# A change to a kernel

A Trainium2 kernel in Tile. Each change is traced through the code before it is run; then its result is given, and at the end why.

## The inputs

From the reference program:

~~~python
D_MODEL = 1024
BATCH = 1
SEQ = 256
DEPTH = 2
DEC_BATCH = 8
DEC_SEQ = 16
PAST_LEN = 128
CHUNK = 64
N_EVEN = (DEPTH + 1) // 2
N_ODD = DEPTH // 2
SC_WIDTH = D_MODEL // 2
SC_CONV = 3
FOX_HEADS = 8
HEAD_DIM = 64
FOX_WIDTH = FOX_HEADS * HEAD_DIM
Q_BLOCK = 128
EVEN_IN = 3 * SC_WIDTH + 3 * FOX_WIDTH + FOX_HEADS
FORGET_BIAS_INIT = 3.0
D_INNER = 2 * D_MODEL
SSM_HEAD_DIM = 64
SSM_HEADS = D_INNER // SSM_HEAD_DIM
SSM_GROUPS = 4
D_STATE = 128
SSM_CONV = 4
CONV_DIM = D_INNER + 2 * SSM_GROUPS * D_STATE
ODD_IN = D_INNER + CONV_DIM + SSM_HEADS
D_FF = 2816
FFN_CONV = 3
EPS = 1e-6
RESID_SCALE = (2 * DEPTH) ** -0.5
kernel_name = 'hybrid_stream_shortconv_fox_ssd_convffn'
~~~

The reference program's inputs, by name, type and shape:

~~~text
x_prompt: float32 [1, 256, 1024]
x_sample: float32 [8, 16, 1024]
cache_fox_k: float32 [1, 8, 128, 8, 64]
cache_fox_v: float32 [1, 8, 128, 8, 64]
cache_fox_logf: float32 [1, 8, 128, 8]
state_sconv: float32 [1, 8, 2, 512]
state_ssm_conv: float32 [1, 8, 3, 3072]
state_ssm: float32 [1, 8, 32, 64, 128]
state_ffn_conv: float32 [2, 8, 2, 2816]
norm_mix: float32 [2, 1024]
norm_ffn: float32 [2, 1024]
w_in_even: float32 [1, 1024, 3080]
conv_a_w: float32 [1, 3, 512]
q_norm: float32 [1, 64]
k_norm: float32 [1, 64]
b_forget: float32 [1, 8]
w_out_even: float32 [1, 1024, 1024]
w_in_odd: float32 [1, 1024, 5152]
ssm_conv_w: float32 [1, 4, 3072]
ssm_conv_b: float32 [1, 3072]
dt_bias: float32 [1, 32]
a_log: float32 [1, 32]
d_skip: float32 [1, 32]
ssm_norm: float32 [1, 2048]
w_out_odd: float32 [1, 2048, 1024]
w_up: float32 [2, 1024, 5632]
ffn_conv_w: float32 [2, 3, 2816]
ffn_conv_b: float32 [2, 2816]
w_down: float32 [2, 2816, 1024]
~~~

## The kernel

This version passes the check below. Parts that the changes do not touch are left out, as marked.

~~~python
from contextlib import ExitStack
import numpy as np
import concourse.bacc as bacc
import concourse.bass as bass
import concourse.tile as tile
from concourse import mybir
from concourse.bass_utils import run_bass_kernel_spmd
F32 = mybir.dt.float32
F32R = mybir.dt.float32r
I32 = mybir.dt.int32
AF = mybir.ActivationFunctionType
ALU = mybir.AluOpType
AX = mybir.AxisListType
PSUM = bass.MemoryType.PSUM
P = 128
NT = 384
KT = 8
NB, LB = 8, 16
NF = 22
# ... lines 20 to 26 stand in the diff
for _n, _w in _COLS:
# ... lines 28 to 34 stand in the diff
    NCST += _w
def _constants():
    c = np.zeros((P, NCST), np.float32)
    i = np.arange(P)
    k, q = i[:, None], i[None, :]
    same = (k // LB) == (q // LB)
    def put(name, a):
        o, w = CCOL[name]
        c[: a.shape[0], o:o + w] = a
    put("ident", np.eye(P))
    put("T", k <= q)
    put("Ts", (k <= q) & same)
    put("U", k > q)
    put("Us", (k > q) & same)
    put("Tj", (i % LB)[:, None] <= np.arange(LB)[None, :])
# ... lines 50 to 57 stand in the diff
    return np.asarray(v).reshape(-1, P).T
def _pack(x):
    x = {k: np.asarray(v) for k, v in x.items()}
    a = {}
    tok = np.concatenate([x["x_prompt"][0], x["x_sample"].reshape(NB * LB, -1)], 0)
    a["x"] = tok.T.reshape(KT, P, NT)
    blocks = []
    def fm(w, cols, kts=None):
        n = w.shape[0] // P
        for c in cols:
            for kt in (range(n) if kts is None else kts):
                blocks.append(w[kt * P:(kt + 1) * P, c:c + P])
    def tm(w, c):
        for kt in range(w.shape[0] // P):
            blocks.append(w[kt * P:(kt + 1) * P, c:c + 512])
# ... lines 73 to 99 left out
    w = np.concatenate(blocks, 1)
    a["w"] = w.reshape(P, -1, RC).transpose(1, 0, 2)
    def small(w):
        return w.reshape(KT, P, -1).transpose(1, 0, 2).reshape(P, -1)
    a["wsm"] = np.concatenate([small(x["w_in_even"][0][:, 3072:]), small(x["w_in_odd"][0][:, 5120:])], 1)
    prm = np.zeros((P, NPRM), np.float32)
    def put(name, arr, off=0):
        o = COL[name] + off
        prm[:, o:o + arr.shape[1]] = arr
    for l in range(2):
        put("g_mix", _cols(x["norm_mix"][l]), 8 * l)
        put("g_ffn", _cols(x["norm_ffn"][l]), 8 * l)
        for t in range(3):
            put("cvf", _cols(x["ffn_conv_w"][l, t]), (3 * l + t) * NF)
        put("cvfb", _cols(x["ffn_conv_b"][l]), l * NF)
    for t in range(3):
        put("cva", _cols(x["conv_a_w"][0, t]), 4 * t)
    for t in range(4):
        put("cvs", _cols(x["ssm_conv_w"][0, t]), 24 * t)
    put("cvsb", _cols(x["ssm_conv_b"][0]))
    put("qg", np.tile(x["q_norm"][0], 2)[:, None])
    def row(v):
        return np.broadcast_to(np.asarray(v)[None, :], (P, len(v)))
    put("bf", row(x["b_forget"][0]))
    put("dtb", row(x["dt_bias"][0]))
    put("alog", row(x["a_log"][0]))
    put("dsk", row(x["d_skip"][0]))
    a["prm"] = prm
    a["cst"] = _constants()
    a["krow"] = row(np.tile(x["k_norm"][0], 8))
# ... lines 130 to 135 left out
    a["st_ffn"] = np.stack([state(x["state_ffn_conv"][l], NF) for l in range(2)])
    ck = x["cache_fox_k"][0].reshape(NB, P, 4, P)
    a["kc"] = ck.transpose(0, 3, 2, 1)
    a["vc"] = x["cache_fox_v"][0].reshape(NB, P, 512)
    a["lfc"] = x["cache_fox_logf"][0].transpose(2, 0, 1)
    a["h0"] = x["state_ssm"][0].reshape(NB, 4, 512, P).transpose(0, 1, 3, 2)
    return {k: np.ascontiguousarray(v) for k, v in a.items()}
_OUT = {
    "o_y": (KT, P, NT), "o_k": (3, P, 512), "o_v": (3, P, 512), "o_lf": (P, 3, 8),
    "o_sc": (P, 4, 18), "o_sm": (P, 24, 27), "o_ff": (2, P, NF, 18),
    "o_hp": (4, P, 512), "o_hs": (NB, 4, P, 512),
}
def _unpack(r):
    tok = r["o_y"].reshape(1024, NT).T
    y_p, y_s = tok[:256].reshape(1, 256, 1024), tok[256:].reshape(NB, LB, 1024)
    def split(t, n):
        t = t.reshape(NT, 8, n)
        return t[:256].reshape(1, 1, 256, 8, n), t[256:].reshape(1, NB, LB, 8, n)
# ... lines 154 to 157 left out
    def conv(t, w):
        f = t.transpose(1, 0, 2).reshape(-1, 9 * w)
        return f[:, :w].T[None], f[:, w:].reshape(-1, NB, w).transpose(1, 2, 0)
    psc, ssc = conv(r["o_sc"], 2)
    psm, ssm = conv(r["o_sm"], 3)
    pf, sf = zip(*[conv(r["o_ff"][l], 2) for l in range(2)])
    hp = r["o_hp"].transpose(0, 2, 1).reshape(1, 1, 32, 64, P)
    hs = r["o_hs"].transpose(0, 1, 3, 2).reshape(1, NB, 32, 64, P)
    out = (y_p, y_s, pk, pv, plf, psc[None], psm[None], hp, np.stack(pf),
           sk, sv, slf, ssc[None], ssm[None], hs, np.stack(sf))
    return tuple(np.ascontiguousarray(o) for o in out)
def build(nc, tc, d, stop=None):
# ... lines 170 to 176 stand in the diff
    aux = ctx.enter_context(tc.tile_pool(name="aux", bufs=4, space=PSUM))
    def pmm(name):
        return mm.tile([P, 512], F32, tag="mm", name=name)
    def paux(name):
        return aux.tile([P, 512], F32, tag="aux", name=name)
    X = cp.tile([P, KT, NT], F32, name="X")
    prm = cp.tile([P, NPRM], F32, name="prm")
    cst = cp.tile([P, NCST], F32, name="cst")
    nc.sync.dma_start(out=prm, in_=d["prm"])
    for kt in range(KT):
        nc.sync.dma_start(out=X[:, kt, :], in_=d["x"][kt])
    nc.scalar.dma_start(out=cst, in_=d["cst"])
    def C(name, n=P):
        o, w = CCOL[name]
        return cst[:n, o:o + w]
    def prc(name, i):
        o = COL[name] + i
        return prm[:, o:o + 1]
    def prr(name, n):
        return prm[:, COL[name]:COL[name] + n]
    ident = C("ident")
    identR = cp.tile([P, P], F32R, name="identR")
    V.tensor_copy(identR, ident)
    causR = cp.tile([P, P], F32R, name="causR")
# ... lines 201 to 206 stand in the diff
    acc = cp.tile([P, NT], F32, name="acc")
    def f32(ap):
        return ap.bitcast(F32)
    def tt(out, a, b, op, eng=None):
        (eng or V).tensor_tensor(out=out, in0=a, in1=b, op=op)
    def stt(out, a, s, b, op0, op1):
        V.scalar_tensor_tensor(out=out, in0=a, scalar=s, in1=b, op0=op0, op1=op1)
    def act(out, a, f, **kw):
        S.activation(out, a, f, **kw)
    def rsqrt(out, x, n, tag):
        yi = tiny.tile([P, n], I32, tag=tag + "i", name=tag + "i")
        V.tensor_scalar(out=yi, in0=x.bitcast(I32), scalar1=1, scalar2=None, op0=ALU.logical_shift_right)
        ym = tiny.tile([P, n], I32, tag=tag + "m", name=tag + "m")
        V.tensor_scalar(out=ym, in0=yi, scalar1=-1.0, scalar2=float(0x5F3759DF), op0=ALU.mult, op1=ALU.add)
        y = f32(ym[:, :])
        for i in range(3):
            a = tiny.tile([P, n], F32, tag=tag + "a", name=tag + "a")
            tt(a, y, y, ALU.mult)
            b = tiny.tile([P, n], F32, tag=tag + "b", name=tag + "b")
            stt(b, a, -0.5, x, ALU.mult, ALU.mult)
            o = out if i == 2 else tiny.tile([P, n], F32, tag=tag + "o", name=tag + "o")
            stt(o, b, 1.5, y, ALU.add, ALU.mult)
            y = o
    def log1pexp(x, n):
        def t(tag, bufs=1):
            return tiny.tile([P, n], F32, tag="l" + tag, name="l" + tag, bufs=bufs)
# ... lines 233 to 237 left out
        V.tensor_scalar_add(den, u, 2.0)
        rz = t("r")
        V.reciprocal(rz, den)
# ... lines 241 to 245 left out
        V.tensor_scalar_mul(p, z2, 1.0 / 17.0)
        for c in (15.0, 13.0, 11.0, 9.0, 7.0, 5.0, 3.0):
            p2 = t("p", 2)
            stt(p2, p, 1.0 / c, z2, ALU.add, ALU.mult)
            p = p2
        w = t("u")
        stt(w, p, 1.0, z, ALU.add, ALU.mult)
        return w
    class Weights:
        def __init__(self):
            self.tiles, self.made, self.raw, self.pos = {}, 0, None, 0
            self.total = d["w"].shape[0] * (RC // WC)
        def make(self):
# ... lines 259 to 262 left out
            h = t % (RC // WC)
            if h == 0:
                self.raw = wraw.tile([P, RC], F32, tag="raw", name="raw")
                nc.sync.dma_start(out=self.raw, in_=d["w"][t // (RC // WC)])
            src = self.raw[:, h * WC:(h + 1) * WC]
# ... lines 268 to 282 left out
        T.matmul(out, lhsT=ah, rhs=bh, start=start, stop=False)
        T.matmul(out, lhsT=ah, rhs=bl, start=False, stop=False)
        T.matmul(out, lhsT=al, rhs=bh, start=False, stop=stop)
    def fm_group(ps, mh, ml, kts, start=True, stop=True):
        kts = list(kts)
        for i, kt in enumerate(kts):
            wh, wl = W.take()
            three(ps[:, :NT], wh, wl, mh[:, kt, :], ml[:, kt, :],
                  start and i == 0, stop and i == len(kts) - 1)
    def tm_group(name):
        ps = [pmm(f"{name}{b}") for b in range(3)]
        for kt in range(KT):
            wh, wl = W.take(512)
            for b in range(3):
                o = slice(b * P, (b + 1) * P)
                three(ps[b], Hh[:, kt, o], Hl[:, kt, o], wh, wl, kt == 0, kt == KT - 1)
        return ps
    wsm = wraw.tile([P, RC], F32, tag="raw", name="wsm")[:, 0:320]
    nc.scalar.dma_start(out=wsm, in_=d["wsm"])
    wsh = cp.tile([P, 320], F32R, name="wsh")
    wsl = cp.tile([P, 320], F32R, name="wsl")
    act(wsh, wsm, AF.Copy)
    tt(wsl, wsm, f32(wsh[:, :]), ALU.subtract)
    def small_group(off, n, name, pool):
        ps = paux(name)
        for kt in range(KT):
            c = slice(off + kt * n, off + (kt + 1) * n)
            three(ps[:n, :NT], wsh[:, c], wsl[:, c], Hh[:, kt, :], Hl[:, kt, :], kt == 0, kt == KT - 1)
        t = pool.tile([P, NT], F32, tag="sq", name=name + "s", bufs=2)
        act(t[:n, :], ps[:n, :NT], AF.Copy)
        ps = paux(name + "t")
        for b in range(3):
            T.transpose(ps[:, b * n:(b + 1) * n], t[:n, b * P:(b + 1) * P], ident[:n, :n])
        return ps
    def norm_tile(kt, gain, layer, pool):
        g = prc(gain, 8 * layer + kt)
        act(Hh[:, kt, :], X[:, kt, :], AF.Copy, scale=g)
        stt(Hl[:, kt, :], X[:, kt, :], g, f32(Hh[:, kt, :]), ALU.mult, ALU.subtract)
        if kt == 0:
            act(acc, X[:, kt, :], AF.Square)
        else:
            sq = pool.tile([P, NT], F32, tag="sq", name="sq", bufs=2)
            act(sq, X[:, kt, :], AF.Square)
            tt(acc, acc, sq, ALU.add)
    def norm_factor(pool, square=False):
        ps = paux("ss")
        for b in range(3):
            T.matmul(ps[:, b:b + 1], lhsT=acc[:, b * P:(b + 1) * P], rhs=C("ones")[:, 0:1], start=True, stop=True)
        v = tiny.tile([P, 3], F32, tag="v", name="v")
        V.tensor_scalar(out=v, in0=ps[:, 0:3], scalar1=1.0 / 1024, scalar2=EPS, op0=ALU.mult, op1=ALU.add)
        r = tiny.tile([P, 3], F32, tag="r", name="r")
        rsqrt(r[:, :], v[:, :], 3, "rq")
        D = pool.tile([P, NT], F32, tag="sq", name="D", bufs=2)
        for b in range(3):
            V.tensor_scalar_mul(D[:, b * P:(b + 1) * P], ident, r[:, b:b + 1])
        ps2 = paux("Rp")
        T.matmul(ps2[:, :NT], lhsT=C("ones")[:, :P], rhs=D, start=True, stop=True)
        act(R, ps2[:, :NT], AF.Copy)
        return r
    def residual(mt, ps):
        tt(X[:, mt, :], X[:, mt, :], ps[:, :NT], ALU.add)
    def tok_s(ap):
        return ap.rearrange("p (b t) -> p b t", t=LB)
    def padded(t, w):
        return t[:, 0:w + 256], t[:, w + 256:w + 256 + NB * (LB + w)].rearrange("p (b t) -> p b t", t=LB + w)
    def finish():
        ctx.close()
# ... lines 350 to 365 stand in the diff
    lfA = e1.tile([8, NB, 144], F32, name="lfA")
    nc.scalar.dma_start(out=lfA[:, :, 0:P], in_=d["lfc"])
    krow = e1.tile([P, 512], F32, name="krow")
    nc.scalar.dma_start(out=krow, in_=d["krow"])
    for kt in range(KT):
        norm_tile(kt, "g_mix", 0, e1)
    r = norm_factor(e1)
    R2 = e0.tile([P, NT], F32, name="R2")
    act(R2, R, AF.Square)
    r2 = tiny.tile([P, 3], F32, tag="r2", name="r2")
    tt(r2, r, r, ALU.mult)
    def heads(ap):
        return ap.rearrange("p (h e) -> p h e", e=64)
    def qk(name):
        ps = tm_group(name)
        raw = e1.tile([P, 3, 512], F32, tag="qk", name=name + "raw", bufs=2)
        ms = tiny.tile([P, 24], F32, tag="ms", name="ms")
        for b in range(3):
            sq = e1.tile([P, 512], F32, tag="hsq", name="hsq", bufs=2)
            act(sq, ps[b], AF.Square)
            V.tensor_copy(raw[:, b, :], ps[b])
            V.reduce_sum(out=ms[:, 8 * b:8 * b + 8], in_=heads(sq[:, :]), axis=AX.X)
        m3 = ms.rearrange("p (b h) -> p b h", h=8)
        t = tiny.tile([P, 24], F32, tag="ms2", name="ms2")
        t3 = t.rearrange("p (b h) -> p b h", h=8)
        tt(t3, m3, r2.unsqueeze(2).broadcast_to([P, 3, 8]), ALU.mult)
        v = tiny.tile([P, 24], F32, tag="ms3", name="ms3")
        V.tensor_scalar(out=v, in0=t, scalar1=1.0 / 64, scalar2=EPS, op0=ALU.mult, op1=ALU.add)
        s = tiny.tile([P, 24], F32, tag="hs", name="hs")
        rsqrt(s[:, :], v[:, :], 24, "hq")
        s2 = tiny.tile([P, 24], F32, tag="hs2", name="hs2")
        tt(s2.rearrange("p (b h) -> p b h", h=8), s.rearrange("p (b h) -> p b h", h=8),
           r.unsqueeze(2).broadcast_to([P, 3, 8]), ALU.mult)
        for b in range(3):
            tt(heads(raw[:, b, :]), heads(raw[:, b, :]),
               s2[:, 8 * b:8 * b + 8].unsqueeze(2).broadcast_to([P, 8, 64]), ALU.mult)
        return raw
    def to_features(src, name):
        ps = paux(name)
        for i in range(4):
            T.transpose(ps[:, i * P:(i + 1) * P], src[:, i * P:(i + 1) * P], ident)
        return ps.rearrange("p (k t) -> p k t", t=P)
    ps = small_group(0, 8, "f", e1)
    fx = tiny.tile([P, 24], F32, tag="fx", name="fx")
    for b in range(3):
        stt(fx[:, 8 * b:8 * b + 8], ps[:, 8 * b:8 * b + 8], r[:, b:b + 1], prr("bf", 8), ALU.mult, ALU.add)
    w = log1pexp(fx, 24)
    mn = tiny.tile([P, 24], F32, tag="mn", name="mn")
    V.tensor_scalar_min(mn, fx, 0.0)
    lf = e1.tile([P, 24], F32, name="lf")
    stt(lf, w, -2.0, mn, ALU.mult, ALU.add)
    nc.gpsimd.dma_start(out=d["o_lf"].rearrange("p b h -> p (b h)"), in_=lf)
    ps = paux("lfT")
    for b in range(3):
        T.transpose(ps[0:8, b * P:(b + 1) * P], lf[:, 8 * b:8 * b + 8], ident)
    lfP = e1.tile([8, 256], F32, name="lfP")
# ... lines 422 to 430 stand in the diff
    for b in range(3):
        ps = to_features(q[:, b, :], "qT")
        if b < 2:
            act(QT[:, :, b * P:(b + 1) * P], ps, AF.Copy, scale=qg8)
        else:
# ... lines 436 to 443 stand in the diff
        nc.gpsimd.dma_start(out=d["o_k"][b], in_=k[:, b, :])
        ps = to_features(k[:, b, :], "kT")
        act(KTt[:, :, b * P:(b + 1) * P], ps, AF.Copy)
    ps = tm_group("v")
    for b in range(3):
        act(vt[:, b, :], ps[b], AF.Copy, scale=r[:, b:b + 1])
        nc.gpsimd.dma_start(out=d["o_v"][b], in_=vt[:, b, :])
# ... lines 451 to 457 stand in the diff
        V.reduce_max(out=nm, in_=ps3, axis=AX.X, negate=True)
        for i in range(n):
            act(out3[:, i, :], ps3[:, i, :], AF.Exp, bias=nm[:, i:i + 1], accum_out=sums[i])
# ... lines 461 to 534 stand in the diff
    pnT = e2.tile([P, P], F32, name="pnT", bufs=1)
    V.tensor_copy(pnT, ps[:, 0:P])
# ... lines 537 to 563 stand in the diff
        fm_group(pu, Hh, Hl, range(KT))
        fm_group(pb, Hh, Hl, range(KT))
        u = e2.tile([P, NT], F32, tag="cu", name="cu")
        tt(u, pu[:, :NT], R2, ALU.mult)
        pad = e2.tile([P, 402], F32, tag="cpad", name="cpad")
        pp_, ps_ = padded(pad, 2)
        G.memset(pp_[:, 0:2], 0.0)
        G.tensor_copy(ps_[:, :, 0:2], stsc[:, i])
        tt(pp_[:, 2:], pg[:, 0:256], u[:, 0:256], ALU.mult)
        tt(ps_[:, :, 2:], tok_s(pg[:, 256:384]), tok_s(u[:, 256:384]), ALU.mult)
        G.tensor_copy(osc[:, i, 0:2], pp_[:, 256:258])
        G.tensor_copy(osc[:, i, 2:18].rearrange("p (b t) -> p b t", t=2), ps_[:, :, 16:18])
        c = e2.tile([P, 402], F32, tag="cc", name="cc")
        act(c[:, 0:400], pad[:, 0:400], AF.Copy, scale=prc("cva", i))
        for t in (1, 2):
            stt(c[:, 0:400], pad[:, t:400 + t], prc("cva", 4 * t + i), c[:, 0:400], ALU.mult, ALU.add)
        gr = e2.tile([P, NT], F32, tag="cg", name="cg")
        tt(gr, pb[:, :NT], R, ALU.mult)
        a = e2.tile([P, NT], F32, tag="sq", name="ca")
        tt(a[:, 0:256], gr[:, 0:256], c[:, 0:256], ALU.mult)
        tt(tok_s(a[:, 256:384]), tok_s(gr[:, 256:384]),
           c[:, 258:402].rearrange("p (b t) -> p b t", t=18)[:, :, 0:16], ALU.mult)
        act(yh[:, i, :], a, AF.Copy)
        tt(yl[:, i, :], a, f32(yh[:, i, :]), ALU.subtract)
    nc.gpsimd.dma_start(out=d["o_sc"], in_=osc)
    def out_proj(nkt, first, after):
        for m0 in (0, 4):
            ps = [pmm("op") for _ in range(4)]
            for m in range(4):
                fm_group(ps[m], yh, yl, range(0, first), True, False)
            for m in range(4):
                fm_group(ps[m], yh, yl, range(first, nkt), False, True)
                residual(m0 + m, ps[m])
                after(m0 + m)
    out_proj(8, 4, lambda mt: norm_tile(mt, "g_ffn", 0, e2))
    r = norm_factor(e2)
# ... lines 600 to 603 left out
    def ffn(layer, after, end):
        fs = ExitStack()
        fp = fs.enter_context(tc.tile_pool(name=f"f{layer}", bufs=2))
        hh = fp.tile([P, NF, NT], F32R, name="hh", bufs=1)
        hl = fp.tile([P, NF, NT], F32R, name="hl", bufs=1)
        st = fp.tile([P, NF, NB, 2], F32, name="st", bufs=1)
        so = fp.tile([P, NF, 18], F32, name="so", bufs=1)
        nc.gpsimd.dma_start(out=st, in_=d["st_ffn"][layer])
        for j in range(NF):
            pa, pg = pmm("fa"), pmm("fg")
            fm_group(pa, Hh, Hl, range(KT))
# ... lines 615 to 617 left out
            G.memset(pp_[:, 0:2], 0.0)
            G.tensor_copy(ps_[:, :, 0:2], st[:, j])
            tt(pp_[:, 2:], pa[:, 0:256], R[:, 0:256], ALU.mult)
            tt(ps_[:, :, 2:], tok_s(pa[:, 256:384]), tok_s(R[:, 256:384]), ALU.mult)
            G.tensor_copy(so[:, j, 0:2], pp_[:, 256:258])
            G.tensor_copy(so[:, j, 2:18].rearrange("p (b t) -> p b t", t=2), ps_[:, :, 16:18])
            c = fp.tile([P, 402], F32, tag="c", name="c")
            act(c[:, 0:400], pad[:, 0:400], AF.Identity, scale=prc("cvf", 3 * layer * NF + j),
                bias=prc("cvfb", layer * NF + j))
            for t in (1, 2):
                stt(c[:, 0:400], pad[:, t:400 + t], prc("cvf", (3 * layer + t) * NF + j), c[:, 0:400],
                    ALU.mult, ALU.add)
            s = fp.tile([P, 402], F32, tag="s", name="s")
            act(s[:, 0:400], c[:, 0:400], AF.Silu)
            gr = fp.tile([P, NT], F32, tag="gr", name="gr")
            tt(gr, pg[:, :NT], R, ALU.mult)
            hd = fp.tile([P, NT], F32, tag="hd", name="hd")
            tt(hd[:, 0:256], gr[:, 0:256], s[:, 0:256], ALU.mult)
            tt(tok_s(hd[:, 256:384]), tok_s(gr[:, 256:384]),
               s[:, 258:402].rearrange("p (b t) -> p b t", t=18)[:, :, 0:16], ALU.mult)
            act(hh[:, j, :], hd, AF.Copy)
            tt(hl[:, j, :], hd, f32(hh[:, j, :]), ALU.subtract)
# ... lines 640 to 648 left out
    r = ffn(0, lambda mt, p: norm_tile(mt, "g_mix", 1, p), norm_factor)
    if stop == "ffn0":
        return finish()
    od = ExitStack()
    o0 = od.enter_context(tc.tile_pool(name="o0", bufs=1))
    o1 = od.enter_context(tc.tile_pool(name="o1", bufs=2))
    sts = o0.tile([P, 24, NB, 3], F32, name="sts")
    osm = o0.tile([P, 24, 27], F32, name="osm")
    nc.gpsimd.dma_start(out=sts, in_=d["st_ssm"])
    dt = o0.tile([P, 96], F32, name="dt")
    dA = o0.tile([P, 96], F32, name="dA")
# ... lines 660 to 665 stand in the diff
        ps = pmm("xbc")
        fm_group(ps, Hh, Hl, range(KT))
        pad = o1.tile([P, 411], F32, tag="pad", name="pad4")
        pp_, ps_ = padded(pad, 3)
        G.memset(pp_[:, 0:3], 0.0)
        G.tensor_copy(ps_[:, :, 0:3], sts[:, i])
        tt(pp_[:, 3:], ps[:, 0:256], R[:, 0:256], ALU.mult)
        tt(ps_[:, :, 3:], tok_s(ps[:, 256:384]), tok_s(R[:, 256:384]), ALU.mult)
        G.tensor_copy(osm[:, i, 0:3], pp_[:, 256:259])
        G.tensor_copy(osm[:, i, 3:27].rearrange("p (b t) -> p b t", t=3), ps_[:, :, 16:19])
        c = o1.tile([P, 411], F32, tag="c", name="c4")
        act(c[:, 0:408], pad[:, 0:408], AF.Identity, scale=prc("cvs", i), bias=prc("cvsb", i))
        for t in (1, 2, 3):
            stt(c[:, 0:408], pad[:, t:408 + t], prc("cvs", 24 * t + i), c[:, 0:408], ALU.mult, ALU.add)
        act(out[:, 0:256], c[:, 0:256], AF.Silu)
        act(tok_s(out[:, 256:384]), c[:, 259:411].rearrange("p (b t) -> p b t", t=19)[:, :, 0:16], AF.Silu)
    ps = small_group(64, 32, "dt", o1)
    dx = tiny.tile([P, 96], F32, tag="dx", name="dx", bufs=1)
    for b in range(3):
        stt(dx[:, 32 * b:32 * b + 32], ps[:, 32 * b:32 * b + 32], r[:, b:b + 1], prr("dtb", 32), ALU.mult, ALU.add)
    w = log1pexp(dx, 96)
    mx = tiny.tile([P, 96], F32, tag="mxx", name="mxx", bufs=1)
    V.tensor_scalar_max(mx, dx, 0.0)
    stt(dt, w, 2.0, mx, ALU.mult, ALU.add)
    ea = tiny.tile([P, 32], F32, tag="ea", name="ea")
# ... lines 691 to 696 stand in the diff
    ps = paux("E")
    for b in range(3):
        a_ = dA[:, 32 * b:32 * b + 32]
        T.matmul(ps[:, 32 * b:32 * b + 32], lhsT=C("T" if b < 2 else "Ts"), rhs=a_, start=True, stop=True)
        T.matmul(ps[:, 96 + 32 * b:128 + 32 * b], lhsT=C("U" if b < 2 else "Us"), rhs=a_, start=True, stop=True)
    T.matmul(ps[:, 192:256], lhsT=C("ones")[:, :P], rhs=dA[:, 0:64], start=True, stop=True)
    T.matmul(ps[:, 256:512], lhsT=C("ones")[:, :P], rhs=dAm.rearrange("p b h -> p (b h)"), start=True, stop=True)
    act(E, ps, AF.Exp)
    tt(wdt, E[:, 96:192], dt, ALU.mult)
    tjd = t512("hn", 2, (P, 32, LB))
    tt(tjd, dA[:, 64:96].unsqueeze(2).broadcast_to([P, 32, LB]),
       C("Tj").unsqueeze(1).broadcast_to([P, 32, LB]), ALU.mult)
    ps = paux("sgS")
    T.matmul(ps, lhsT=C("Us"), rhs=tjd.rearrange("p h j -> p (h j)"), start=True, stop=True)
    act(decS, ps, AF.Exp)
    def channels(g):
        Bg, Cg = t512("B", 2, (P, NT)), t512("C", 2, (P, NT))
        conv4(16 + g, Bg)
        conv4(20 + g, Cg)
        ps = paux("cb")
        for b in range(3):
            o = slice(b * P, (b + 1) * P)
            T.matmul(ps[:, o], lhsT=Bg[:, o], rhs=Cg[:, o], start=True, stop=True)
        CB = t512("CB", 2, (P, 3, P))
        for b in range(3):
            tt(CB[:, b, :], ps[:, b * P:(b + 1) * P], C("T" if b < 2 else "Ts"), ALU.mult)
# ... lines 723 to 731 stand in the diff
            ps = paux("xT")
# ... lines 733 to 742 stand in the diff
        ys, S0 = [], None
        for b in range(3):
            o = slice(b * P, (b + 1) * P)
# ... lines 746 to 765 stand in the diff
                dsv = decS[:, 128 * g:128 * g + 128].rearrange("p (h j) -> p h j", j=LB)
                tt(mix.rearrange("p h (b j) -> p h b j", j=LB),
                   tok_s(CB[:, 2, :]).unsqueeze(1).broadcast_to([P, 8, NB, LB]),
                   dsv.unsqueeze(2).broadcast_to([P, 8, NB, LB]), ALU.mult)
            py = paux("y")
            for h in range(8):
                T.matmul(py[:, 64 * h:64 * h + 64], lhsT=mix[:, h, :], rhs=xdt[:, 64 * h:64 * h + 64],
                         start=True, stop=True)
            tt(y, y, py, ALU.add)
            if b == 1:
# ... lines 776 to 805 stand in the diff
                ph = paux("S")
                T.matmul(ph, lhsT=Bt[:, b, :], rhs=xw, start=True, stop=True)
                if b == 0:
                    S0 = t512("S0", 1)
                    act(S0, ph, AF.Copy)
                else:
                    S1 = t512("hn")
                    tt(heads(S1[:, :]), heads(S0[:, :]), bc64(E[:, 224 + 8 * g:232 + 8 * g]), ALU.mult)
                    tt(S1, S1, ph, ALU.add)
                    nc.gpsimd.dma_start(out=d["o_hp"][g], in_=S1)
            ys.append(y)
        return ys
    def project_z():
        ps = tm_group("z")
        zs = t512("zs", 1, (P, 3, 512))
        for b in range(3):
            act(zs[:, b, :], ps[b], AF.Silu, scale=r[:, b:b + 1])
        return zs
    def gate(g, ys, zs):
        ssq = tiny.tile([P, 3], F32, tag="ssq", name="ssq")
        for b in range(3):
            tt(ys[b], ys[b], zs[:, b, :], ALU.mult)
            act(t512("xdt"), ys[b], AF.Square, accum_out=ssq[:, b:b + 1])
        v = tiny.tile([P, 3], F32, tag="v", name="v")
        V.tensor_scalar(out=v, in0=ssq, scalar1=1.0 / 512, scalar2=EPS, op0=ALU.mult, op1=ALU.add)
        rg = tiny.tile([P, 3], F32, tag="rg", name="rg")
        rsqrt(rg[:, :], v[:, :], 3, "rq")
        snr = t512("snr", 1)
        nc.gpsimd.dma_start(out=snr, in_=d["snrow"][:, 512 * g:512 * g + 512])
        yh = o1.tile([P, 4, NT], F32R, tag="yh", name="yh2", bufs=1)
        yl = o1.tile([P, 4, NT], F32R, tag="yl", name="yl2", bufs=1)
        for b in range(3):
            stt(ys[b], ys[b], rg[:, b:b + 1], snr, ALU.mult, ALU.mult)
            ps = to_features(ys[b], "yT")
            o = slice(b * P, (b + 1) * P)
            act(yh[:, :, o], ps, AF.Copy)
            tt(yl[:, :, o], ps, f32(yh[:, :, o]), ALU.subtract)
        return yh, yl
    def add_out(yh, yl, last):
        for mt in range(KT):
            ps = pmm("op")
            fm_group(ps, yh, yl, range(4))
            residual(mt, ps)
            if last:
                norm_tile(mt, "g_ffn", 1, o1)
    cur, out = channels(0), None
    for g in range(4):
        ys = scan(g, *cur)
# ... lines 854 to 861 left out
    r = norm_factor(o1)
# ... lines 863 to 880 left out
~~~

## The check

Each version is built for the chip and then run in the instruction-level simulator with its race detector on. The run must end, and the outputs must be finite and agree with the reference within bounds. A version can fail by a data race, a semaphore race, a deadlock, NaN or inf, wrong values, a read of memory that it has not written, or a refusal by the build. The simulator fills memory that was never written with NaN and refuses most reads of bytes that still belong to an earlier tile. Tile gives a tile its slot at its first write; tiles of one tag take their slots in the order in which the code first writes them, while other ready work may be reordered; a deadlock over slots is found when the kernel is built. The race detector takes semaphore waits and drains, with what follows from them, as order. Queue order serves between TensorE's matmuls and transposes, except in the row-tile case below; on another engine it does not order a compute instruction's write after an earlier compute instruction's read, whatever the distance. It also counts as data races, when nothing orders them, two engines on one PSUM bank and 32-partition quadrant, reads included; two matmuls from different row tiles of one tiling mode into one bank and quadrant; and two Pool instructions in which different Q7 cores both read or both write the same 16 partitions, the cores being counted from each operand's start partition. A wait on an engine's compute instruction covers its earlier compute instructions. Most reads of SBUF or PSUM bytes last written under another tensor's name are refused, padding included.

## Change 1, to the kernel above

~~~diff
--- before.py
+++ after.py
@@ -20,7 +20,7 @@
 EPS = 1e-6
 NEG = -1.0e30
 WC = 1024
-RC = 2048
+RC = 1024
 _COLS = [("g_mix", 16), ("g_ffn", 16), ("cva", 12), ("cvf", 132), ("cvfb", 44),
          ("cvs", 96), ("cvsb", 24), ("qg", 1), ("bf", 8), ("dtb", 32), ("alog", 32), ("dsk", 32)]
 COL, NPRM = {}, 0
@@ -28,7 +28,7 @@
     COL[_n] = NPRM
     NPRM += _w
 _CST = [("ident", 128), ("T", 128), ("Ts", 128), ("U", 128), ("Us", 128), ("Tj", 16),
-        ("caus", 128), ("smask", 16), ("bmask", 8), ("nid8", 8), ("nidS", 128), ("ones", 256)]
+        ("caus", 128), ("smask", 16), ("bmask", 8), ("bmask4", 4), ("nid8", 8), ("nidS", 128), ("ones", 256)]
 CCOL, NCST = {}, 0
 for _n, _w in _CST:
     CCOL[_n] = (NCST, _w)
@@ -50,8 +50,12 @@
     put("caus", np.where(q > k, NEG, 0.0))
     put("smask", np.where(np.arange(LB)[None, :] > (i % LB)[:, None], NEG, 0.0))
     put("bmask", (i // LB)[:, None] == np.arange(NB)[None, :])
-    put("nid8", -np.eye(8))
-    put("nidS", np.where(np.arange(8)[:, None] == q // LB, -1.0, 0.0))
+    put("bmask4", ((i % 64) // LB)[:, None] == np.arange(4)[None, :])
+    j8 = np.arange(8)
+    h64 = np.full((P, 1), -1)
+    h64[0:8, 0], h64[32:40, 0] = j8, j8
+    put("nid8", np.where(h64 == j8[None, :], -1.0, 0.0))
+    put("nidS", np.where(h64 == q // LB, -1.0, 0.0))
     put("ones", np.ones((P, 256)))
     return c
 def _cols(v):
@@ -170,7 +174,7 @@
     ctx = ExitStack()
     V, S, G, T = nc.vector, nc.scalar, nc.gpsimd, nc.tensor
     cp = ctx.enter_context(tc.tile_pool(name="cp", bufs=1))
-    wraw = ctx.enter_context(tc.tile_pool(name="wraw", bufs=2))
+    wraw = ctx.enter_context(tc.tile_pool(name="wraw", bufs=3))
     wsp = ctx.enter_context(tc.tile_pool(name="wsp", bufs=3))
     tiny = ctx.enter_context(tc.tile_pool(name="tiny", bufs=2))
     mm = ctx.enter_context(tc.tile_pool(name="mm", bufs=4, space=PSUM))
@@ -201,6 +205,12 @@
     V.tensor_copy(causR, C("caus"))
     smaskR = cp.tile([P, LB], F32R, name="smaskR")
     V.tensor_copy(smaskR, C("smask"))
+    nid8R = cp.tile([P, 8], F32R, name="nid8R")
+    V.tensor_copy(nid8R, C("nid8"))
+    nidSR = cp.tile([64, P], F32R, name="nidSR")
+    V.tensor_copy(nidSR, C("nidS", 64))
+    UR = cp.tile([P, P], F32R, name="UR")
+    V.tensor_copy(UR, C("U"))
     Hh = cp.tile([P, KT, NT], F32R, name="Hh")
     Hl = cp.tile([P, KT, NT], F32R, name="Hl")
     R = cp.tile([P, NT], F32, name="R")
@@ -350,16 +360,18 @@
     ev = ExitStack()
     e0 = ev.enter_context(tc.tile_pool(name="e0", bufs=1))
     QT = e0.tile([P, 4, 256], F32, name="QT")
-    Qb = e0.tile([P, 4, NB, P], F32, name="Qb")
+    Qb = e0.tile([P, 4, NB, 32], F32, name="Qb")
     KTt = e0.tile([P, 4, NT], F32, name="KTt")
     vt = e0.tile([P, 3, 512], F32, name="vt")
     yh = e0.tile([P, KT, NT], F32R, name="yh")
     yl = e0.tile([P, KT, NT], F32R, name="yl")
-    cumP = e0.tile([8, 256], F32, name="cumP")
-    cumS = e0.tile([8, NB, 144], F32, name="cumS")
+    cumP = e0.tile([P, 256], F32R, name="cumP")
+    cumS = e0.tile([64, NB * 144], F32R, name="cumS")
+    V.memset(f32(cumP[:, :]), 0.0)
+    V.memset(f32(cumS[:, :]), 0.0)
     stsc = e0.tile([P, 4, NB, 2], F32, name="stsc")
     osc = e0.tile([P, 4, 18], F32, name="osc")
-    G.memset(Qb.rearrange("p k b c -> p (k b c)"), 0.0)
+    V.memset(Qb.rearrange("p k b c -> p (k b c)"), 0.0)
     nc.scalar.dma_start(out=stsc, in_=d["st_sc"])
     e1s = ExitStack()
     e1 = e1s.enter_context(tc.tile_pool(name="e1", bufs=1))
@@ -422,9 +434,14 @@
     V.tensor_copy(lfP, ps[0:8, 0:256])
     V.tensor_copy(lfA[:, :, P:P + LB], ps[0:8, 256:384].rearrange("p (b t) -> p b t", t=LB))
     on8 = C("ones", 8)
-    V.tensor_tensor_scan(cumP, on8, lfP, 0.0, ALU.mult, ALU.add)
+    cum = e1.tile([8, 256 + NB * 144], F32, name="cum")
+    V.tensor_tensor_scan(cum[:, 0:256], on8, lfP, 0.0, ALU.mult, ALU.add)
     for b in range(NB):
-        V.tensor_tensor_scan(cumS[:, b, :], on8[:, 0:144], lfA[:, b, :], 0.0, ALU.mult, ALU.add)
+        o = 256 + 144 * b
+        V.tensor_tensor_scan(cum[:, o:o + 144], on8[:, 0:144], lfA[:, b, :], 0.0, ALU.mult, ALU.add)
+    for dst, c in ((cumP, cum[:, 0:256]), (cumS, cum[:, 256:])):
+        act(dst[0:8, :], c, AF.Copy)
+        tt(dst[32:40, :], c, f32(dst[0:8, :]), ALU.subtract)
     qg8 = tiny.tile([P, 1], F32, tag="qg8", name="qg8")
     V.tensor_scalar_mul(qg8, prc("qg", 0), 0.125)
     q = qk("q")
@@ -436,8 +453,7 @@
             for kt in range(4):
                 for half in range(2):
                     rows = slice(64 * half, 64 * half + 64)
-                    h = 2 * kt + half
-                    V.tensor_scalar_mul(Qb[rows, kt, :, 16 * h:16 * h + 16], tok_s(ps[rows, kt, :]), qg8[rows, :])
+                    V.tensor_scalar_mul(Qb[rows, kt, :, 16 * half:16 * half + 16], tok_s(ps[rows, kt, :]), qg8[rows, :])
     k = qk("k")
     for b in range(3):
         tt(k[:, b, :], k[:, b, :], krow, ALU.mult, G)
@@ -451,7 +467,6 @@
     e1s.close()
     e2s = ExitStack()
     e2 = e2s.enter_context(tc.tile_pool(name="e2", bufs=2))
-    nid8 = C("nid8", 8)
     def softmax(ps3, out3, sums):
         n = len(sums)
         nm = tiny.tile([P, n], F32, tag="mx", name="mx")
@@ -461,74 +476,78 @@
     for qb in range(2):
         nk = P * (qb + 1)
         nh = 512 // nk
-        po = paux("po")
-        sums = tiny.tile([P, 8], F32, tag="sums", name="sums")
+        po = paux("po").rearrange("p (k t) -> p k t", t=P)
         for h0 in range(0, 8, 2 * nh):
             banks = [paux("s").rearrange("p (h k) -> p h k", k=nk) for _ in range(2)]
+            for par in range(2):
+                for i in range(nh):
+                    h = h0 + 2 * i + par
+                    T.matmul(banks[par][:, i, :], lhsT=nid8R[:, h:h + 1].broadcast_to([P, P]), rhs=cumP[:, 0:nk],
+                             start=i == 0, stop=False)
+                    T.matmul(banks[par][:, i, nk - P:nk], lhsT=identR, rhs=causR, start=False, stop=False)
             for i in range(nh):
-                for par in range(2):
-                    h = h0 + 2 * i + par
-                    s3 = banks[par]
-                    T.matmul(s3[:, i, :], lhsT=nid8[:, h:h + 1].broadcast_to([8, P]), rhs=cumP[:, 0:nk],
-                             start=i == 0, stop=False)
-                    T.matmul(s3[:, i, nk - P:nk], lhsT=identR, rhs=causR, start=False, stop=False)
                 for par in range(2):
                     kt = (h0 + 2 * i) // 2
                     rows = slice(64 * par, 64 * par + 64)
                     T.matmul(banks[par][:, i, :], lhsT=QT[rows, kt, qb * P:(qb + 1) * P], rhs=KTt[rows, kt, 0:nk],
                              start=False, stop=i == nh - 1)
+            pts = []
             for par in range(2):
                 pr = e2.tile([P, nh, nk], F32, tag="pr", name="pr")
-                softmax(banks[par], pr, [sums[:, h0 + 2 * i + par:h0 + 2 * i + par + 1] for i in range(nh)])
+                sm = tiny.tile([P, nh], F32, tag="sm", name="sm")
+                softmax(banks[par], pr, [sm[:, i:i + 1] for i in range(nh)])
+                rs = tiny.tile([P, nh], F32, tag="rs", name="rs")
+                V.reciprocal(rs, sm)
+                tt(pr, pr, rs.unsqueeze(2).broadcast_to([P, nh, nk]), ALU.mult)
                 pt = paux("pt")
                 for i in range(nh):
                     for kb in range(qb + 1):
                         o = (i * (qb + 1) + kb) * P
                         T.transpose(pt[:, o:o + P], pr[:, i, kb * P:(kb + 1) * P], ident)
-                pts = e2.tile([P, 512], F32, tag="pts", name="pts")
-                V.tensor_copy(pts, pt)
-                for i in range(nh):
-                    h = h0 + 2 * i + par
-                    for kb in range(qb + 1):
-                        o = (i * (qb + 1) + kb) * P
-                        first = h0 == 0 and par == 0 and i == 0 and kb == 0
-                        T.matmul(po[:, 64 * h:64 * h + 64], lhsT=pts[:, o:o + P], rhs=vt[:, kb, 64 * h:64 * h + 64],
-                                 start=first, stop=h == 7 and kb == qb)
-        rs = tiny.tile([P, 8], F32, tag="rs", name="rs")
-        V.reciprocal(rs, sums)
-        ao = e2.tile([P, 512], F32, tag="ao", name="ao", bufs=1)
-        tt(heads(ao[:, :]), heads(po[:, :]), rs.unsqueeze(2).broadcast_to([P, 8, 64]), ALU.mult)
-        ps = to_features(ao, "aoT")
+                ptt = e2.tile([P, 512], F32, tag="pts", name="pts", bufs=3)
+                V.tensor_copy(ptt, pt)
+                pts.append(ptt)
+            for i in range(nh):
+                kt = h0 // 2 + i
+                for kb in range(qb + 1):
+                    o = (i * (qb + 1) + kb) * P
+                    for par in range(2):
+                        h = 2 * kt + par
+                        T.matmul(po[64 * par:64 * par + 64, kt, :], lhsT=vt[:, kb, 64 * h:64 * h + 64],
+                                 rhs=pts[par][:, o:o + P], start=kt == 0 and kb == 0, stop=kt == 3 and kb == qb)
         o = slice(qb * P, (qb + 1) * P)
-        act(yh[:, 4:8, o], ps, AF.Copy)
-        tt(yl[:, 4:8, o], ps, f32(yh[:, 4:8, o]), ALU.subtract)
+        act(yh[:, 4:8, o], po, AF.Copy)
+        tt(yl[:, 4:8, o], po, f32(yh[:, 4:8, o]), ALU.subtract)
     pn = e2.tile([P, NB, LB], F32, name="pn", bufs=1)
     pTp = e2.tile([P, NB, P], F32, name="pTp", bufs=1)
+    rS = e2.tile([P, NB], F32, name="rS", bufs=1)
     for b0 in range(0, NB, 3):
         nb = min(3, NB - b0)
         ps = paux("ss")
         s3 = ps[:, :nb * 144].rearrange("p (b k) -> p b k", k=144)
+        T.matmul(ps[:, :nb * 144], lhsT=nidSR, rhs=cumS[:, 144 * b0:144 * (b0 + nb)], start=True, stop=False)
+        for i in range(nb):
+            T.matmul(s3[:, i, P:144], lhsT=identR, rhs=smaskR, start=False, stop=False)
         for i in range(nb):
             b = b0 + i
             kc = e2.tile([P, 4, P], F32, tag="kvc", name="kc", bufs=3)
             nc.sync.dma_start(out=kc, in_=d["kc"][b])
-            T.matmul(s3[:, i, :], lhsT=C("nidS", 8), rhs=cumS[:, b, :], start=i == 0, stop=False)
-            T.matmul(s3[:, i, P:144], lhsT=identR, rhs=smaskR, start=False, stop=False)
-            for kt in range(4):
-                T.matmul(s3[:, i, 0:P], lhsT=Qb[:, kt, b, :], rhs=kc[:, kt, :], start=False, stop=False)
-                T.matmul(s3[:, i, P:144], lhsT=Qb[:, kt, b, :], rhs=KTt[:, kt, 256 + LB * b:256 + LB * (b + 1)],
-                         start=False, stop=i == nb - 1 and kt == 3)
+            for new in range(2):
+                for kt in range(4):
+                    rows = slice(32 * kt, 32 * kt + 32)
+                    if new:
+                        T.matmul(s3[rows, i, P:144], lhsT=Qb[:, kt, b, :], rhs=KTt[:, kt, 256 + LB * b:256 + LB * (b + 1)],
+                                 start=False, stop=i == nb - 1)
+                    else:
+                        T.matmul(s3[rows, i, 0:P], lhsT=Qb[:, kt, b, :], rhs=kc[:, kt, :], start=False, stop=False)
         pr = e2.tile([P, nb, 144], F32, tag="prs", name="prs")
         sm = tiny.tile([P, nb], F32, tag="sms", name="sms")
         softmax(s3, pr, [sm[:, i:i + 1] for i in range(nb)])
-        rs = tiny.tile([P, nb], F32, tag="rss", name="rss")
-        V.reciprocal(rs, sm)
-        pp = e2.tile([P, nb, P], F32, tag="pp", name="pp")
-        tt(pp, pr[:, :, 0:P], rs.unsqueeze(2).broadcast_to([P, nb, P]), ALU.mult)
-        tt(pn[:, b0:b0 + nb, :], pr[:, :, P:144], rs.unsqueeze(2).broadcast_to([P, nb, LB]), ALU.mult)
+        V.reciprocal(rS[:, b0:b0 + nb], sm)
+        V.tensor_copy(pn[:, b0:b0 + nb, :], pr[:, :, P:144])
         pt = paux("pt")
         for i in range(nb):
-            T.transpose(pt[:, i * P:(i + 1) * P], pp[:, i, :], ident)
+            T.transpose(pt[:, i * P:(i + 1) * P], pr[:, i, 0:P], ident)
         V.tensor_copy(pTp[:, b0:b0 + nb, :], pt[:, :nb * P].rearrange("p (b k) -> p b k", k=P))
     ps = paux("pn")
     T.transpose(ps[:, 0:P], pn.rearrange("p b t -> p (b t)"), ident)
@@ -537,27 +556,30 @@
     pTm = e2.tile([P, NB, P], F32, name="pTm", bufs=1)
     for b in range(NB):
         V.tensor_scalar_mul(pTm[:, b, :], pnT, C("bmask")[:, b:b + 1])
-    pa = [paux("pa") for _ in range(2)]
-    for kt in range(4):
-        o = (kt % 2) * 256
-        T.matmul(pa[kt // 2][:, o:o + 256], lhsT=vt[:, 2, kt * P:(kt + 1) * P], rhs=pTm[:, :, 32 * kt:32 * kt + 32],
-                 start=kt % 2 == 0, stop=False)
-    for b in range(NB):
-        vc = e2.tile([P, 512], F32, tag="kvc", name="vc", bufs=3)
-        nc.sync.dma_start(out=vc, in_=d["vc"][b])
-        for kt in range(4):
-            o = (kt % 2) * 256 + 32 * b
-            T.matmul(pa[kt // 2][:, o:o + 32], lhsT=vc[:, kt * P:(kt + 1) * P], rhs=pTp[:, b, 32 * kt:32 * kt + 32],
-                     start=False, stop=b == NB - 1 and kt % 2 == 1)
     for j in range(2):
+        pa = paux("pa")
+        for i in range(4):
+            b = 4 * j + i
+            vc = e2.tile([P, 512], F32, tag="kvc", name="vc", bufs=3)
+            nc.sync.dma_start(out=vc, in_=d["vc"][b])
+            for new in range(2):
+                for kt in range(4):
+                    lhs = (pTm if new else pTp)[:, b, 32 * kt:32 * kt + 32]
+                    rhs = (vt[:, 2, :] if new else vc)[:, kt * P:(kt + 1) * P]
+                    T.matmul(pa[32 * kt:32 * kt + 32, i * P:(i + 1) * P], lhsT=lhs, rhs=rhs,
+                             start=i == 0 and not new, stop=i == 3 and new == 1)
+        ao = e2.tile([P, 4, P], F32, tag="ao", name="ao", bufs=1)
+        tt(ao, pa.rearrange("p (b c) -> p b c", c=P), rS[:, 4 * j:4 * j + 4].unsqueeze(2).broadcast_to([P, 4, P]), ALU.mult)
+        ps = paux("aoT")
+        for i in range(4):
+            T.transpose(ps[:, i * P:(i + 1) * P], ao[:, i, :], ident)
         for half in range(2):
             rows = slice(64 * half, 64 * half + 64)
-            src = pa[j].rearrange("p (k b c) -> p k b c", k=2, c=32)[rows, :, :, 16 * half:16 * half + 16]
-            for kk in range(2):
-                kt = 4 + 2 * j + kk
-                oh = tok_s(yh[rows, kt, 256:384])
-                act(oh, src[:, kk], AF.Copy)
-                tt(tok_s(yl[rows, kt, 256:384]), src[:, kk], f32(oh), ALU.subtract)
+            src = ps.rearrange("p (b k c) -> p k b c", b=4, c=32)[rows, :, :, 16 * half:16 * half + 16]
+            o = slice(256 + 64 * j, 320 + 64 * j)
+            oh = yh[rows, 4:8, o].rearrange("p k (b t) -> p k b t", t=LB)
+            act(oh, src, AF.Copy)
+            tt(yl[rows, 4:8, o].rearrange("p k (b t) -> p k b t", t=LB), src, f32(oh), ALU.subtract)
     for i in range(4):
         pg, pu, pb = pmm("gc"), pmm("gu"), pmm("gb")
         fm_group(pg, Hh, Hl, range(KT))
@@ -660,6 +682,9 @@
     E = o0.tile([P, 512], F32, name="E")
     wdt = o0.tile([P, 96], F32, name="wdt")
     decS = o0.tile([P, 512], F32, name="decS")
+    Cms = [o0.tile([P, NB, 32], F32, name=f"Cm{i}") for i in range(2)]
+    for t in Cms:
+        V.memset(t.rearrange("p b c -> p (b c)"), 0.0)
     def t512(tag, bufs=2, shape=(P, 512)):
         return o1.tile(list(shape), F32, tag=tag, name=tag + "_", bufs=bufs)
     def conv4(i, out):
@@ -691,6 +716,10 @@
     act(ea, prr("alog", 32), AF.Exp)
     stt(dA.rearrange("p (b h) -> p b h", h=32), dt.rearrange("p (b h) -> p b h", h=32), -1.0,
         ea.unsqueeze(1).broadcast_to([P, 3, 32]), ALU.mult, ALU.mult)
+    dAh = o0.tile([P, 64], F32R, name="dAh")
+    dAl = o0.tile([P, 64], F32R, name="dAl")
+    act(dAh, dA[:, 0:64], AF.Copy)
+    tt(dAl, dA[:, 0:64], f32(dAh[:, :]), ALU.subtract)
     dAm = t512("hn", 2, (P, NB, 32))
     tt(dAm, dA[:, 64:96].unsqueeze(1).broadcast_to([P, NB, 32]),
        C("bmask").unsqueeze(2).broadcast_to([P, NB, 32]), ALU.mult)
@@ -723,9 +752,27 @@
         ps = paux("bT")
         for b in range(3):
             T.transpose(ps[:, b * P:(b + 1) * P], Bg[:, b * P:(b + 1) * P], ident)
-        Bt = t512("Bt", 2, (P, 3, P))
-        act(Bt, ps[:, :NT].rearrange("p (b n) -> p b n", n=P), AF.Copy)
-        xt = t512("xt", 2, (P, 3, 512))
+        Bt = t512("Bt", 2, (P, 2, P))
+        act(Bt, ps[:, :256].rearrange("p (b n) -> p b n", n=P), AF.Copy)
+        pB = ps[:, 256:384]
+        Bd = t512("Bd", 1, (P, 2, P))
+        for side in range(2):
+            for half in range(2):
+                act(Bd[64 * half:64 * half + 64, side, :], pB[64 * side:64 * side + 64, :], AF.Copy)
+        Bh = o1.tile([P, NB, P], F32R, tag="Bh", name="Bh", bufs=1)
+        for bb in range(NB):
+            act(Bh[:, bb, :], Bd[:, bb // 4, :], AF.Copy, scale=C("bmask4")[:, bb % 4:bb % 4 + 1])
+        B2 = o1.tile([P, P], F32R, tag="B2", name="B2", bufs=1)
+        act(B2, pB, AF.Copy)
+        Bl2 = t512("Bl2", 1, (P, P))
+        tt(Bl2, pB, f32(B2[:, :]), ALU.subtract)
+        Bl = o1.tile([P, NB, P], F32R, tag="Bl", name="Bl", bufs=1)
+        tt(Bl, Bl2.unsqueeze(1).broadcast_to([P, NB, P]), C("bmask").unsqueeze(2).broadcast_to([P, NB, P]), ALU.mult, G)
+        Cm = Cms[g % 2]
+        c4 = Cg[:, 256:384].rearrange("p (j two t) -> p j two t", two=2, t=LB)
+        for two in range(2):
+            G.tensor_copy(Cm[:, two::2, 16 * two:16 * two + 16], c4[:, :, two, :])
+        xt = t512("xt", 1, (P, 3, 512))
         for i in range(4):
             xf = t512("xf", 2, (P, NT))
             conv4(4 * g + i, xf)
@@ -733,10 +780,10 @@
             for b in range(3):
                 T.transpose(ps[:, b * P:(b + 1) * P], xf[:, b * P:(b + 1) * P], ident)
             act(xt[:, :, i * P:(i + 1) * P], ps[:, :NT].rearrange("p (b n) -> p b n", n=P), AF.Copy)
-        return Cg, CB, Bt, xt
+        return Cg, Cm, CB, Bt, Bh, Bl, xt
     def bc64(ap):
         return ap.unsqueeze(2).broadcast_to([P, 8, 64])
-    def scan(g, Cg, CB, Bt, xt):
+    def scan(g, Cg, Cm, CB, Bt, Bh, Bl, xt):
         h8 = slice(8 * g, 8 * g + 8)
         def col(t, b, off=0):
             return t[:, off + 32 * b + 8 * g:off + 32 * b + 8 * g + 8]
@@ -746,20 +793,27 @@
             x3 = heads(xt[:, b, :])
             xdt = t512("xdt")
             tt(heads(xdt[:, :]), x3, bc64(col(dt, b)), ALU.mult)
-            xw = t512("xw")
+            xw = t512("xw", 1)
             tt(heads(xw[:, :]), x3, bc64(col(wdt, b)), ALU.mult)
+            if b == 2:
+                xs = o1.tile([P, 2, 512], F32R, tag="xs", name="xs", bufs=1)
+                for side in range(2):
+                    own, other = slice(64 * side, 64 * side + 64), slice(64 - 64 * side, 128 - 64 * side)
+                    act(xs[own, side, :], xw[own, :], AF.Copy)
+                    tt(xs[other, side, :], xw[own, :], f32(xs[own, side, :]), ALU.subtract)
             y = t512("y", 4)
             tt(heads(y[:, :]), x3, bc64(prr("dsk", 32)[:, h8]), ALU.mult)
             mix = t512("mix", 1, (P, 8, P))
             if b < 2:
                 for hf in range(2):
-                    td = t512("td", 3, (P, 4, P))
                     c0 = 32 * b + 8 * g + 4 * hf
-                    tt(td, C("T").unsqueeze(1).broadcast_to([P, 4, P]),
-                       dA[:, c0:c0 + 4].unsqueeze(2).broadcast_to([P, 4, P]), ALU.mult, G)
                     ps = paux("sg")
-                    T.matmul(ps, lhsT=C("U"), rhs=td.rearrange("p h q -> p (h q)"), start=True, stop=True)
-                    dec = t512("td", 3, (P, 4, P))
+                    for i, part in enumerate((dAh, dAl)):
+                        td = o1.tile([P, 4, P], F32R, tag="tdr", name="tdr", bufs=2)
+                        tt(td, C("T").unsqueeze(1).broadcast_to([P, 4, P]),
+                           f32(part[:, c0:c0 + 4]).unsqueeze(2).broadcast_to([P, 4, P]), ALU.mult, G)
+                        T.matmul(ps, lhsT=UR, rhs=td.rearrange("p h q -> p (h q)"), start=i == 0, stop=i == 1)
+                    dec = t512("td", 2, (P, 4, P))
                     act(dec.rearrange("p h q -> p (h q)"), ps, AF.Exp)
                     tt(mix[:, 4 * hf:4 * hf + 4, :], dec, CB[:, b, :].unsqueeze(1).broadcast_to([P, 4, P]), ALU.mult)
             else:
@@ -776,30 +830,22 @@
                 pi = paux("yi")
                 T.matmul(pi, lhsT=Cg[:, o], rhs=S0, start=True, stop=True)
             if b == 2:
-                pi_t = paux("yiT")
-                Bm = t512("Bm", 1, (P, NB, P))
-                for bb in range(NB):
-                    V.tensor_scalar_mul(Bm[:, bb, :], Bt[:, 2, :], C("bmask")[:, bb:bb + 1])
-                for bb in range(NB):
+                pi = paux("yi")
+                for bb in (0, 2, 4, 6, 1, 3, 5, 7):
                     h0 = t512("h0")
                     nc.sync.dma_start(out=h0, in_=d["h0"][bb, g])
-                    for i in range(4):
-                        T.matmul(pi_t[:, i * P + LB * bb:i * P + LB * (bb + 1)], lhsT=h0[:, i * P:(i + 1) * P],
-                                 rhs=Cg[:, 256 + LB * bb:256 + LB * (bb + 1)], start=True, stop=True)
+                    rows = slice(32 * (bb // 2), 32 * (bb // 2) + 32)
+                    T.matmul(pi[rows, :], lhsT=Cm[:, bb, :], rhs=h0, start=bb % 2 == 0, stop=bb % 2 == 1)
                     ph = paux("hn")
-                    T.matmul(ph, lhsT=Bm[:, bb, :], rhs=xw, start=True, stop=True)
+                    T.matmul(ph, lhsT=Bh[:, bb, :], rhs=xs[:, bb // 4, :], start=True, stop=False)
+                    T.matmul(ph, lhsT=Bl[:, bb, :], rhs=xs[:, bb // 4, :], start=False, stop=True)
                     hn = t512("hn")
                     tt(heads(hn[:, :]), heads(h0[:, :]), bc64(E[:, 256 + 32 * bb + 8 * g:264 + 32 * bb + 8 * g]),
                        ALU.mult, G)
                     tt(hn, hn, ph, ALU.add)
                     nc.gpsimd.dma_start(out=d["o_hs"][bb, g], in_=hn)
-                yiT = t512("yi")
-                act(yiT, pi_t, AF.Copy)
-                pi = paux("yi")
-                for i in range(4):
-                    T.transpose(pi[:, i * P:(i + 1) * P], yiT[:, i * P:(i + 1) * P], ident)
             if b:
-                yi = t512("yi")
+                yi = t512("yi", 1)
                 tt(heads(yi[:, :]), heads(pi[:, :]), bc64(col(E, b)), ALU.mult)
                 tt(y, y, yi, ALU.add)
             if b < 2:
~~~

### Trace

1. Hunks in order.
- `RC` 2048→1024; `wraw` bufs 2→3.
- New constant `bmask4`; `nid8`/`nidS` get −1 rows at partitions 0–7 and 32–39; F32R copies `nid8R`, `nidSR`, `UR`.
- `Qb` shrinks to [P,4,8,32]; `cumP` [P,256] and `cumS` [64,1152] become F32R, zeroed by VectorE.
- Scans go to `cum`, then split hi/lo.
- Prompt attention: `po` feature-major, `pr` normalised in place, `pts` bufs 3.
- Sample attention: 32-partition column tiles, `rS`, `pa` per j, `ao`.
- Odd layer: `Cms`, `dAh/dAl`, `Bd`, `Bh`, `B2`, `Bl2`, `Bl`, `xs`, `tdr`; `xt`, `xw`, `yi` bufs 1, `td` 2; `pi` written directly.

2. Weights. `RC // WC` = 1, so `h` = 0 on every tile, with one DMA of `d["w"][t]` each. The pack reshapes by the same `RC`. `wsm` takes 320 of 1024 columns. Part of `make` and all of `take` are left out.

3. Cumulative log-forget. Are all K rows written before the matmul? `V.memset(f32(cumP[:, :]), 0.0)` covers 128 partitions and the `cumS` memset covers 64, each under the tile's own name. `act(dst[0:8, :], c)` writes hi. `tt(dst[32:40, :], c, f32(dst[0:8, :]))` writes lo, with both inputs starting at partition 0, so the equal-start rule for two SBUF inputs holds. Column h of `nid8R` is −1 at rows h and 32+h, giving −(hi+lo). `nidS` column q selects head q//16; the filler −1 in `h64` matches no head. On an F32R matmul operand whose zero rows were written through an fp32 view, the Trainium skill does not say; the value is 0.0 in those rows.

4. Prompt scores. qb=0: nk=128, nh=4, h0=0. qb=1: nk=256, nh=2, h0=0,4. `start=i == 0` clears each bank on all four quadrants; later i overwrite fresh columns, and mask and QK add. Do row tiles 0 and 64 meet in a bank? `banks[par]` takes only `rows` of its own par, so they do not.

5. `po` flags. `start=kt == 0 and kb == 0` fires for par 0 on partitions 0–63 and par 1 on 64–127. The Trainium skill, "PSUM — Partial Sum Buffer", states that a first matmul clears bits only in the quadrants it writes, so par 1 leaves par 0 intact. For qb=1: kt0 kb0 starts, kb1 adds; kt1 kb0 finds clear bits in columns 128–255 and overwrites; h0=4 gives kt 2,3 with no start. Output row 64·par+e, block kt is feature 128·kt+64·par+e, the layout of `yh[:, 4+kt]`. `pr` is normalised before the transpose, which replaces the removed `ao` scaling.

6. `aux` slots (4). First writes run banks0, banks1, pt0, pt1, po; banks free after their softmax. At qb=1, h0=4: po + two banks + pt0 = 4, and pt1 takes a slot freed by banks0 or pt0, neither needing later work. `pts` holds 2 of 3. No cycle forms.

7. Sample scores. `Qb[rows, kt, :, 16*half:…]` with output rows 32·kt+16·half+t = 16h+t agrees with `nidS` and `smask`. The first matmul spans 432, 432, 288 columns, within one bank, with `start=True` on all partitions; everything after accumulates. Outputs start at 0, 32, 64, 96. The Trainium skill, "TensorE: Matmul & The Clock Gate", lists exactly these tile positions, while also noting a quadrant-3 bus remark; its measured 4×4 packing uses all four. All these matmuls sit on row tile 0.

8. Sample values. j=0, i=0, new=0 starts each quadrant 32·kt once; new=1 adds; i=1..3 overwrite new columns, then add. `pa[(h,t), i, (half',e)]` is scaled by `rS[:, 4j:4j+4]`, fully written for b0=0,3,6. After the transpose, `"p (b k c) -> p k b c"` with `rows` = half and `c` = 16·half picks half' = half. Targets are 256:320 and 320:384, so all sample tokens of `yh[:, 4:8]` get written. Both `pTp` and `pn` are unnormalised, and the scale is applied once.

9. Segment decay. c0 peaks at 32+24+4 = 60, so c0+4 = 64 fits `dAh`. Two matmuls, start then stop, sum U·T·(hi+lo). `tdr` bufs 2 frees after each matmul; `dec` alone uses `td`.

10. `pi` for b=2. `Cm[:, two::2, 16*two:…]` takes batch bb = 2j+two; the other half keeps the memset zeros in every group. Order 0,2,4,6 starts four distinct quadrants; 1,3,5,7 add. Row 32·(bb//2)+16·(bb%2)+t = 16·bb+t is the token order that the removed transposes produced. `pi` plus cycling `ph` need at most the remaining three slots.

11. State update. Side 0 of `xs`: partitions 0–63 hi, 64–127 lo of tokens 0–63; side 1 mirrored for tokens 64–127. Both inputs of the subtract start at `own`. `Bd[:, side]` holds that side's tokens in both halves, and `bmask4` keeps (i%64)//16 = bb%4, so `Bh` gives Bhi·(xhi+xlo). `Bl` is masked by i//16 = bb, the own half, giving Blo·xhi. For bb=5: side 1, rows 16–31 (lo) and 80–95 (hi); `Bl` rows 80–95. The product is the three-term split. `B2` rounds the same values as `Bh`.

12. Engines. ScalarE and VectorE both read the `bT` bank through `pB`; Tile serialises two engines on one bank of a tensor. The new GpSimd instructions touch only SBUF, and every operand starts at partition 0, so each core stays on its own 16 partitions.

13. Single buffers. `xt`, `Bh`, `Bl` of group g are last read in `scan(g)`. The loop opens with `ys = scan(g, *cur)`, so the next `channels` call follows it; the rest of the loop is left out. `xw` of block b is read by `ph` before block b+1 writes it, and `yi` by the add that directly follows.

14. Space per partition, odd layer, in bytes. Added: Cms 2048, dAh/dAl 512, Bd 1024, Bh 4096, B2 512, Bl2 512, Bl 4096, xs 4096, tdr 4096, `cp` and constants about 1100, total about 22,090. Removed: xt 6144, xw 2048, td 2048, yi 2048, Bm 4096, Bt 1024, wraw 4096 = 21,504. Net growth is about 600 bytes; the absolute total cannot be formed. In the even layer `Qb` frees 12,288 against `cum` 5,632.

15. Weighing. No traced index, flag or slot count leads to a fault. The riskiest new access is the interleaved accumulation into `pi[rows, :]` and `pa`, closed by `start=bb % 2 == 0` in order 0,2,4,6 and by `start=i == 0 and not new` on separate quadrants. The remaining risk is a build refusal over the fp32-view memset, the partition-96 outputs or the small space growth, none shown by the printed lines. The version is expected to pass.

Verdict before the run: it passes the check (chance of passing: 60 in 100).

### Result

The version passed the check.

## Why change 1 passed

A near version failed with a data race:

~~~text
PsumBankConflict: PSUM bank conflict (core 0): PE WRITE(s_756) and the earlier PE WRITE(s_756) both use PSUM bank 4, partitions 0-31, and nothing orders them: the earlier instruction is PE instruction #289 and engine PE is only synchronized with PE instructions through #235. PSUM collision: two Tensor Engine matmuls from different row tiles (stationary operands at SBUF partitions 0 and 64, tiling mode 64x128) write the same PSUM bank quadrant (partitions 0-127 and 0-127) without ordering. The PE array runs different row tiles of one tiling mode concurrently; on trn2 this is NRT error 1004 (PSUM_COLLISION) at 4 or more fp32 columns per matmul and silently wrong sums at 1-2 columns.
[cut]
~~~

From that version to this one:

~~~diff
--- before.py
+++ after.py
@@ -53,5 +53,5 @@
     put("bmask4", ((i % 64) // LB)[:, None] == np.arange(4)[None, :])
     j8 = np.arange(8)
-    h64 = np.full((64, 1), -1)
+    h64 = np.full((P, 1), -1)
     h64[0:8, 0], h64[32:40, 0] = j8, j8
     put("nid8", np.where(h64 == j8[None, :], -1.0, 0.0))
@@ -206,6 +206,6 @@
     smaskR = cp.tile([P, LB], F32R, name="smaskR")
     V.tensor_copy(smaskR, C("smask"))
-    nid8R = cp.tile([64, 8], F32R, name="nid8R")
-    V.tensor_copy(nid8R, C("nid8", 64))
+    nid8R = cp.tile([P, 8], F32R, name="nid8R")
+    V.tensor_copy(nid8R, C("nid8"))
     nidSR = cp.tile([64, P], F32R, name="nidSR")
     V.tensor_copy(nidSR, C("nidS", 64))
@@ -366,5 +366,5 @@
     yh = e0.tile([P, KT, NT], F32R, name="yh")
     yl = e0.tile([P, KT, NT], F32R, name="yl")
-    cumP = e0.tile([64, 256], F32R, name="cumP")
+    cumP = e0.tile([P, 256], F32R, name="cumP")
     cumS = e0.tile([64, NB * 144], F32R, name="cumS")
     V.memset(f32(cumP[:, :]), 0.0)
@@ -483,5 +483,5 @@
                 for i in range(nh):
                     h = h0 + 2 * i + par
-                    T.matmul(banks[par][:, i, :], lhsT=nid8R[:, h:h + 1].broadcast_to([64, P]), rhs=cumP[:, 0:nk],
+                    T.matmul(banks[par][:, i, :], lhsT=nid8R[:, h:h + 1].broadcast_to([P, P]), rhs=cumP[:, 0:nk],
                              start=i == 0, stop=False)
                     T.matmul(banks[par][:, i, nk - P:nk], lhsT=identR, rhs=causR, start=False, stop=False)
~~~

The weak place is the pair of prompt score banks. `banks[1]` receives the QK matmul with `lhsT=QT[rows, kt, ...]`, `rows` = 64:128, a 64-row tile at partition 64. It also receives the bias and mask matmuls, whose stationary operands start at partition 0.

The rule comes from the check and the message, and the Trainium skill, "PSUM — Partial Sum Buffer", agrees: two matmuls from different row tiles of one tiling mode must not write one bank and quadrant unordered.

In the near version the bias matmul had `broadcast_to([64, P])` over a 64-partition `cumP`, so it was the 64x128 tile at partition 0. That matches "partitions 0 and 64, tiling mode 64x128" on `s_756`. The message quotes no lines; the pair is likely that matmul and the par=1 QK.

Here `broadcast_to([P, P])`, with `nid8R`, `cumP` and `h64` at 128 rows, makes it a full-height matmul outside that mode. The added rows are zero in both operands, so the sums are unchanged. The earlier kernel's `broadcast_to([8, P])` was likely safe through a different mode. `nidSR` stays at 64 rows because every matmul into the sample score bank starts at partition 0.

Whether the chip orders matmuls across tiling modes: not run.

The trace in hindsight. Step 4 asked the deciding question but closed it on a false reason: "`banks[par]` takes only `rows` of its own par". `banks[1]` also takes the `nid8R` and `identR` matmuls from partition 0; their 128-row height keeps it safe. Step 15 therefore ranked `pi` and `pa` above this access. The space sums of step 14 recount correctly (21,504 removed, about 22,090 added). Steps 2 and 13 rested on left-out lines. The result settles, for the build and simulator only, the fp32-view memset, the outputs at partition 96 and the space growth.

To carry over. When a change alters the partition count of a matmul's stationary operand, list every matmul that writes the same PSUM bank with its row count and start partition. Two of one tiling mode from different row tiles, such as 64 rows at 0 and at 64, collide where they write the same quadrant of that bank, unless something orders them.
